# Final normalisation split over Scalar, GpSimd and Vector, with Sqrt table preloads and filler matmuls before the last statistics

A Trainium2 kernel in raw Bass, reviewed for correctness before it was run.

## The reference

~~~python
import jax, jax.numpy as jnp
from jax import lax
import numpy as np
D_MODEL = 1024
BATCH = 1
SEQ = 512
DEPTH = 2
GRID_W = 64
CTX_LEN = 256
N_Q_HEADS = 8
N_KV_HEADS = 2
GROUP = N_Q_HEADS // N_KV_HEADS
HEAD_DIM = 64
ATTN_WIDTH = N_Q_HEADS * HEAD_DIM
KV_WIDTH = N_KV_HEADS * HEAD_DIM
CONV_WIDTH = D_MODEL - ATTN_WIDTH
IN_WIDTH = ATTN_WIDTH + 2 * KV_WIDTH + 2 * CONV_WIDTH
CONV_KERNEL = 31
CONV_PAD = CONV_KERNEL // 2
WINDOW = 128
BLOCK_Q = 128
SPAN = BLOCK_Q + 2 * WINDOW
D_FF = -(-8 * D_MODEL // (3 * 256)) * 256
ROPE_BASE = 10000.0
ROPE_HALF = HEAD_DIM // 2
ROPE_FREQS = HEAD_DIM // 4
EPS = 1e-6
NEG_INF = -1e30
SCALE = HEAD_DIM ** -0.5
kernel_name = "hybrid_swa_conformer_dit"
def rmsnorm(x, g):
    xf = x.astype(jnp.float32)
    y = xf * lax.rsqrt(jnp.mean(xf * xf, axis=-1, keepdims=True) + EPS)
    return (y * g.astype(jnp.float32)).astype(x.dtype)
def layernorm(x, g, b):
    xf = x.astype(jnp.float32)
    mu = jnp.mean(xf, axis=-1, keepdims=True)
    var = jnp.mean(jnp.square(xf - mu), axis=-1, keepdims=True)
    y = (xf - mu) * lax.rsqrt(var + EPS)
    return (y * g.astype(jnp.float32) + b.astype(jnp.float32)).astype(x.dtype)
def modulate(h, shift, scale):
    return h * (1 + scale) + shift
def axial_angles(n_tokens):
    rows = n_tokens // GRID_W
    r = jnp.broadcast_to(jnp.arange(rows, dtype=jnp.float32)[:, None], (rows, GRID_W)).reshape(-1)
    col = jnp.broadcast_to(jnp.arange(GRID_W, dtype=jnp.float32)[None, :], (rows, GRID_W)).reshape(-1)
    freqs = ROPE_BASE ** (-jnp.arange(ROPE_FREQS, dtype=jnp.float32) / ROPE_FREQS)
    return r[:, None] * freqs, col[:, None] * freqs
def rope_1d(x, ang):
    cos = jnp.cos(ang)[:, None, :].astype(x.dtype)
    sin = jnp.sin(ang)[:, None, :].astype(x.dtype)
    x1, x2 = x[..., :ROPE_FREQS], x[..., ROPE_FREQS:]
    return jnp.concatenate([x1 * cos - x2 * sin, x1 * sin + x2 * cos], axis=-1)
def rope_2d(x, ang_r, ang_c):
    return jnp.concatenate([rope_1d(x[..., :ROPE_HALF], ang_r), rope_1d(x[..., ROPE_HALF:], ang_c)], axis=-1)
def split_in(p):
    q = p[..., :ATTN_WIDTH]
    k = p[..., ATTN_WIDTH:ATTN_WIDTH + KV_WIDTH]
    v = p[..., ATTN_WIDTH + KV_WIDTH:ATTN_WIDTH + 2 * KV_WIDTH]
    u = p[..., ATTN_WIDTH + 2 * KV_WIDTH:]
    return q, k, v, u
def latent_attention(q, k, v, k_ctx, v_ctx, sink):
    B, N = q.shape[0], q.shape[1]
    L = k_ctx.shape[1]
    nb = N // BLOCK_Q
    qb = q.reshape(B, nb, BLOCK_Q, N_KV_HEADS, GROUP, HEAD_DIM)
    pad = ((0, 0), (WINDOW, WINDOW), (0, 0), (0, 0))
    kp = jnp.pad(k, pad)
    vp = jnp.pad(v, pad)
    idx = jnp.arange(nb)[:, None] * BLOCK_Q + jnp.arange(SPAN)[None, :]
    kb = kp[:, idx]
    vb = vp[:, idx]
    qpos = jnp.arange(nb)[:, None] * BLOCK_Q + jnp.arange(BLOCK_Q)[None, :]
    kpos = idx - WINDOW
    valid = ((jnp.abs(qpos[:, :, None] - kpos[:, None, :]) <= WINDOW)
             & (kpos[:, None, :] >= 0) & (kpos[:, None, :] < N))
    s_loc = jnp.einsum('bnqhgd,bnkhd->bnhgqk', qb, kb).astype(jnp.float32) * SCALE
    s_loc = jnp.where(valid[None, :, None, None], s_loc, NEG_INF)
    s_ctx = jnp.einsum('bnqhgd,bchd->bnhgqc', qb, k_ctx).astype(jnp.float32) * SCALE
    s_sink = jnp.broadcast_to(sink.astype(jnp.float32).reshape(N_KV_HEADS, GROUP, 1, 1),
                              (B, nb, N_KV_HEADS, GROUP, BLOCK_Q, 1))
    p = jax.nn.softmax(jnp.concatenate([s_loc, s_ctx, s_sink], axis=-1), axis=-1).astype(v.dtype)
    o = (jnp.einsum('bnhgqk,bnkhd->bnqhgd', p[..., :SPAN], vb)
         + jnp.einsum('bnhgqc,bchd->bnqhgd', p[..., SPAN:SPAN + L], v_ctx))
    return o.reshape(B, N, ATTN_WIDTH)
def context_attention(q_c, k_c, v_c, sink):
    B, L = q_c.shape[0], q_c.shape[1]
    qg = q_c.reshape(B, L, N_KV_HEADS, GROUP, HEAD_DIM)
    s = jnp.einsum('bqhgd,bkhd->bhgqk', qg, k_c).astype(jnp.float32) * SCALE
    s_sink = jnp.broadcast_to(sink.astype(jnp.float32).reshape(N_KV_HEADS, GROUP, 1, 1),
                              (B, N_KV_HEADS, GROUP, L, 1))
    p = jax.nn.softmax(jnp.concatenate([s, s_sink], axis=-1), axis=-1)[..., :L].astype(v_c.dtype)
    o = jnp.einsum('bhgqk,bkhd->bqhgd', p, v_c)
    return o.reshape(B, L, ATTN_WIDTH)
def conv_module(u, w_dw, b_dw, ln_g, ln_b):
    z = u[..., :CONV_WIDTH] * jax.nn.sigmoid(u[..., CONV_WIDTH:])
    z = lax.conv_general_dilated(z, w_dw[:, None, :], window_strides=(1,),
                                 padding=((CONV_PAD, CONV_PAD),),
                                 dimension_numbers=('NWC', 'WIO', 'NWC'),
                                 feature_group_count=CONV_WIDTH) + b_dw
    return jax.nn.silu(layernorm(z, ln_g, ln_b))
def merge_groups(a_out, cv_out, g_a, g_c, w_o):
    return jnp.concatenate([rmsnorm(a_out, g_a), rmsnorm(cv_out, g_c)], axis=-1) @ w_o
def swiglu(h, w_gu, w_dn):
    gu = h @ w_gu
    return (jax.nn.silu(gu[..., :D_FF]) * gu[..., D_FF:]) @ w_dn
def setup_inputs(seed: int = 0) -> dict:
    key = jax.random.key(seed)
    ks = jax.random.split(key, 20)
    f32 = jnp.float32
    nrm = lambda k, shape, s: jax.random.normal(k, shape, f32) * s
    return {
        "x": nrm(ks[0], (BATCH, SEQ, D_MODEL), 1.0),
        "c": nrm(ks[1], (BATCH, D_MODEL), 1.0),
        "ctx": nrm(ks[2], (BATCH, CTX_LEN, D_MODEL), 1.0),
        "c_ctx": nrm(ks[3], (D_MODEL,), 1.0),
        "w_ada": nrm(ks[4], (DEPTH, D_MODEL, 6 * D_MODEL), D_MODEL ** -0.5),
        "b_ada": nrm(ks[5], (DEPTH, 6 * D_MODEL), 0.02),
        "g_mix": 1.0 + nrm(ks[6], (DEPTH, D_MODEL), 0.05),
        "w_in": nrm(ks[7], (DEPTH, D_MODEL, IN_WIDTH), D_MODEL ** -0.5),
        "attn_sink": nrm(ks[8], (DEPTH, N_Q_HEADS), 1.0),
        "w_dw": nrm(ks[9], (DEPTH, CONV_KERNEL, CONV_WIDTH), CONV_KERNEL ** -0.5),
        "b_dw": nrm(ks[10], (DEPTH, CONV_WIDTH), 0.02),
        "ln_g": 1.0 + nrm(ks[11], (DEPTH, CONV_WIDTH), 0.05),
        "ln_b": nrm(ks[12], (DEPTH, CONV_WIDTH), 0.02),
        "g_attn_out": 1.0 + nrm(ks[13], (DEPTH, ATTN_WIDTH), 0.05),
        "g_conv_out": 1.0 + nrm(ks[14], (DEPTH, CONV_WIDTH), 0.05),
        "w_out": nrm(ks[15], (DEPTH, D_MODEL, D_MODEL), D_MODEL ** -0.5),
        "g_ffn": 1.0 + nrm(ks[16], (DEPTH, D_MODEL), 0.05),
        "w_gate_up": nrm(ks[17], (DEPTH, D_MODEL, 2 * D_FF), D_MODEL ** -0.5),
        "w_down": nrm(ks[18], (DEPTH, D_FF, D_MODEL), D_FF ** -0.5),
        "g_final": 1.0 + nrm(ks[19], (D_MODEL,), 0.05),
    }
def reference(x, c, ctx, c_ctx, w_ada, b_ada, g_mix, w_in, attn_sink, w_dw, b_dw, ln_g, ln_b,
              g_attn_out, g_conv_out, w_out, g_ffn, w_gate_up, w_down, g_final):
    B, N = x.shape[0], x.shape[1]
    L = ctx.shape[1]
    ang_r, ang_c = axial_angles(N)
    silu_c = jax.nn.silu(c)
    silu_cc = jax.nn.silu(c_ctx)
    for l in range(DEPTH):
        last = l == DEPTH - 1
        mod = (silu_c @ w_ada[l] + b_ada[l])[:, None, :]
        sh1, sc1, gt1, sh2, sc2, gt2 = jnp.split(mod, 6, axis=-1)
        mod_c = silu_cc @ w_ada[l] + b_ada[l]
        csh1, csc1, cgt1, csh2, csc2, cgt2 = jnp.split(mod_c, 6, axis=-1)
        h = modulate(rmsnorm(x, g_mix[l]), sh1, sc1)
        hc = modulate(rmsnorm(ctx, g_mix[l]), csh1, csc1)
        q, k, v, u = split_in(h @ w_in[l])
        q = rope_2d(q.reshape(B, N, N_Q_HEADS, HEAD_DIM), ang_r, ang_c)
        k = rope_2d(k.reshape(B, N, N_KV_HEADS, HEAD_DIM), ang_r, ang_c)
        v = v.reshape(B, N, N_KV_HEADS, HEAD_DIM)
        if last:
            kv_c = hc @ w_in[l][:, ATTN_WIDTH:ATTN_WIDTH + 2 * KV_WIDTH]
            k_c, v_c = kv_c[..., :KV_WIDTH], kv_c[..., KV_WIDTH:]
        else:
            q_c, k_c, v_c, u_c = split_in(hc @ w_in[l])
        k_c = k_c.reshape(B, L, N_KV_HEADS, HEAD_DIM)
        v_c = v_c.reshape(B, L, N_KV_HEADS, HEAD_DIM)
        a_out = latent_attention(q, k, v, k_c, v_c, attn_sink[l])
        cv_out = conv_module(u, w_dw[l], b_dw[l], ln_g[l], ln_b[l])
        x = x + gt1 * merge_groups(a_out, cv_out, g_attn_out[l], g_conv_out[l], w_out[l])
        h2 = modulate(rmsnorm(x, g_ffn[l]), sh2, sc2)
        x = x + gt2 * swiglu(h2, w_gate_up[l], w_down[l])
        if not last:
            a_c = context_attention(q_c.reshape(B, L, N_Q_HEADS, HEAD_DIM), k_c, v_c, attn_sink[l])
            cv_c = conv_module(u_c, w_dw[l], b_dw[l], ln_g[l], ln_b[l])
            ctx = ctx + cgt1 * merge_groups(a_c, cv_c, g_attn_out[l], g_conv_out[l], w_out[l])
            hc2 = modulate(rmsnorm(ctx, g_ffn[l]), csh2, csc2)
            ctx = ctx + cgt2 * swiglu(hc2, w_gate_up[l], w_down[l])
    return rmsnorm(x, g_final)
_drawn_inputs = setup_inputs
def setup_inputs(seed=0):
    import zlib
    import numpy as np
    out = dict(_drawn_inputs(seed))
    spreads = {}
    factors = {'attn_sink': 8.0, 'b_dw': 3.931, 'ln_b': 5.275}
    for name, (base, spread) in spreads.items():
        noise = np.random.default_rng([zlib.crc32(name.encode()), seed]).standard_normal(out[name].shape)
        drawn = base * np.exp(spread * noise) if base else spread * noise
        out[name] = __import__('jax').numpy.asarray(drawn.astype(out[name].dtype))
    for name, factor in factors.items():
        out[name] = (out[name] * factor).astype(out[name].dtype)
    return out
~~~

## The kernel before

This version passed the check below.

Parts that the change does not touch are left out, as marked.

~~~python
import math
from contextlib import ExitStack
import numpy as np
import concourse.bass as bass
from concourse import mybir
F32, F32R, BF16 = mybir.dt.float32, mybir.dt.float32r, mybir.dt.bfloat16
ALU, ACT, AX = mybir.AluOpType, mybir.ActivationFunctionType, mybir.AxisListType
P = 128
D = 1024
DT = D // P
DEPTH = 2
N, L = 512, 256
T = N + L
TB, NB, LB = T // P, N // P, L // P
HEADS, KV, HD = 8, 2, 64
GRP = HEADS // KV
AW = HEADS * HD
CW = D - AW
CT = CW // P
TAPS = 31
PAD = TAPS // 2
HC = N + 2
HW = HC + L + 2
D_FF = 2816
FT = D_FF // P
CHUNKS = (8, 8, 6)
GRID_W, FREQS = 64, HD // 4
EPS = 1e-6
SCALE = HD ** -0.5
MASKED = -1e30
MODS = 6
AG = 3
AGW = MODS * D // AG
CC = N + PAD
ZW = PAD + N + PAD + L + PAD + 3
SH = 4
TG = -(-TAPS // SH)
QC = P // SH
RW = CC + L + SH * (TG - 1) + 2
# ... lines 40 to 44 left out
LAYER_COLS = n_
OFF["g_final"], OFF["cond"] = DEPTH * LAYER_COLS, DEPTH * LAYER_COLS + DT
COLS = DEPTH * LAYER_COLS + DT + 2 * DT
PHASES = [("u", 4, 8), ("qkv", 3, 8), ("ob", 2, 8), ("oa", 2, 8)]
for c_, k_ in enumerate(CHUNKS):
    PHASES += [(f"gu{c_}", k_, 8), (f"dn{c_}", 4, k_)]
PAIRS_OF = {name_: pairs_ for name_, pairs_, _ in PHASES}
FIRST, USES = {}, {}
# ... lines 53 to 58 left out
PAIRS = n_
KTILES = [k for _l in range(DEPTH) for _n, pairs, k in PHASES for _p in range(pairs)]
KEY_TILES = [[(0, 1, 4, 5)], [(0, 2, 4), (1, 5)], [(1, 3, 5), (2, 4)], [(2, 3, 4, 5)], [(4, 5)], [(4, 5)]]
MASK_AT = [(1, 1, 2), (0, 0, 2), (0, 0, 2), (0, 0, 1)]
def key_columns(tokens, tiles):
    if tiles == (0, 1, 4, 5):
        return tokens.rearrange("p (a c) -> p a c", c=2 * P)[:, 0:3:2, :]
# ... lines 66 to 79 left out
def hybrid_backbone(nc, xT, params, w_ada, w_conv, w_mix, w_out, w_gu, w_dn0, w_dn1, w_dn2,
                    rope, ident_in, masks_in, out):
    with ExitStack() as ctx:
        def sb(name, shape, dt=F32):
            return ctx.enter_context(nc.sbuf_tensor(name, shape, dt))
        def sem(name):
            return ctx.enter_context(nc.semaphore(name))
# ... lines 87 to 93 left out
        with ExitStack() as s:
            ada_sum_ctx = s.enter_context(nc.sbuf_tensor("ada_sum_context", [P, AGW], F32))
# ... lines 96 to 119 left out
        per_tok = sb("per_tok", [P, 2, TB])
        mx = sb("row_max", [P, 4])
        marks = sb("marks", [P, 2])
        nmax = sb("neg_max", [P, 4])
        nsink = sb("nsink", [P, DEPTH, HEADS])
        esink = sb("esink", [P, 4])
        psums = sb("psums", [P, 4])
        eps = sb("eps", [P, 1])
        sum_mark = sb("sum_mark", [P, 1])
        with ExitStack() as h_scope:
            hH = h_scope.enter_context(nc.sbuf_tensor("h_high", [P, DT, HW], F32R))
            hL = h_scope.enter_context(nc.sbuf_tensor("h_low", [P, DT, HW], F32R))
            with ExitStack() as s:
                z = s.enter_context(nc.sbuf_tensor("z_padded", [P, CT, ZW], F32))
                cv = s.enter_context(nc.sbuf_tensor("conv", [P, CT, T], F32))
                K2 = s.enter_context(nc.sbuf_tensor("k_stacked", [P, KV, 2, T], F32R))
                Q2 = s.enter_context(nc.sbuf_tensor("q_stacked", [P, HEADS, T], F32R))
            with ExitStack() as s:
                conv_high = s.enter_context(nc.sbuf_tensor("conv_high", [P, CT, ZW], F32R))
                conv_low = s.enter_context(nc.sbuf_tensor("conv_low", [P, CT, T], F32R))
                s.enter_context(nc.sbuf_tensor("gap_k_stacked", [P, KV * 2 * T], F32))
                attn_high = s.enter_context(nc.sbuf_tensor("attn_high", [P, CT, T], F32R))
                attn_low = s.enter_context(nc.sbuf_tensor("attn_low", [P, CT, T], F32R))
            with ExitStack() as s:
                s.enter_context(nc.sbuf_tensor("gap_z_conv", [P, CT * (ZW + T)], F32))
                s.enter_context(nc.sbuf_tensor("gap_k", [P, KV * 2 * T + HEADS * T - 2 * SH * RW], F32))
                zr = [s.enter_context(nc.sbuf_tensor(f"z_shifted{j}", [P, SH, RW], F32)) for j in range(2)]
            with ExitStack() as s:
                ada_first = [s.enter_context(nc.sbuf_tensor(f"ada_first{j}", [P, AGW], F32)) for j in range(DT - 1)]
            with ExitStack() as s:
                s.enter_context(nc.sbuf_tensor("gap_conv", [P, CT * (ZW + T)], F32))
                ada_in_u = s.enter_context(nc.sbuf_tensor("ada_in_u", [P, AGW], F32))
            with ExitStack() as s:
                s.enter_context(nc.sbuf_tensor("gap_ff", [P, 2 * max(CHUNKS) * T], F32))
                ada_in_ff = s.enter_context(nc.sbuf_tensor("ada_in_ff", [P, AGW], F32))
            with ExitStack() as s:
                aH = s.enter_context(nc.sbuf_tensor("ff_high", [P, max(CHUNKS), T], F32R))
                aL = s.enter_context(nc.sbuf_tensor("ff_low", [P, max(CHUNKS), T], F32R))
        with ExitStack() as s:
            prob = s.enter_context(nc.sbuf_tensor("prob", [P, 3, 5 * P], F32))
            V = s.enter_context(nc.sbuf_tensor("v_tokens", [P, TB, KV * HD], F32))
            s.enter_context(nc.sbuf_tensor("gap", [P, CT * HW - 5 * P * 3 - TB * KV * HD], F32))
            aT = s.enter_context(nc.sbuf_tensor("attn_out", [P, CT, T], F32))
            s.enter_context(nc.sbuf_tensor("gap2", [P, CT * (HW - T)], F32))
            PT = s.enter_context(nc.sbuf_tensor("probT", [P, 2, 5, GRP, P], F32))
        bank = ctx.enter_context(nc.psum_tensor("banks", [P, 8, 512], F32))
        wide = bank[:].rearrange("p b n -> p (b n)")
        ADA, SMALL, BC, PTB = 4, 5, 6, 4
# ... lines 168 to 197 left out
        s_ok, max_ok, exp_ok, prob_ok = sem("scores_done"), sem("max_ready"), sem("exp_ready"), sem("prob_ready")
        row_ok, sink_ok, recip_ok = sem("row_max_ready"), sem("sink_added"), sem("inv_sum_ready")
        pt_ps, pt_ok = sem("prob_transposed"), sem("probT_ready")
        pv_ok, a_ok = sem("pv_done"), sem("attn_group_ready")
        dev_ok = sem("conv_deviation_squared")
        ln_d, ln_y, ln_s = sem("conv_centred"), sem("conv_scaled"), sem("conv_silu_done")
        conv_sum, conv_hi, conv_lo = sem("conv_sum_ready"), sem("conv_high_ready"), sem("conv_low_ready")
        an_ok = sem("attn_normalised")
        ff_high, ff_low = sem("ff_high_ready"), sem("ff_low_ready")
        y_ok = sem("out_tile_ready")
        dve_self, pool_self = sem("dve_self"), sem("pool_self")
        def col(name, i, layer=0):
            o = (layer * LAYER_COLS if name not in ("g_final", "cond") else 0) + OFF[name] + i
            return par[:, o:o + 1]
        def streams(context):
            return [(0, N, 0)] + ([(N, T, 1)] if context else [])
        def hcols(a, b):
            return slice(a, b) if a < N else slice(a + HC - N, b + HC - N)
        def mod_cols(context):
# ... lines 217 to 227 left out
        STATS = [(l, s) for l in range(DEPTH) for s in ("n1", "mean", "var", "cn", "an", "n2")] + [(DEPTH, "n1")]
# ... lines 229 to 245 left out
        ADA_IN = {(0, "u"): 1, (0, "qkv"): 2, (0, "gu0"): 3, (0, "gu1"): 4, (0, "dn1"): 5}
        ON_PE = ("u", "qkv")
        SUM_IN, TURN_IN = {(0, "dn0"): 3, (0, "dn1"): 4, (0, "gu2"): 5}, {(0, "qkv"): 1}
        def units_before(unit):
            return DT * (unit[0] - 3) + unit[1]
        def gates_before(layer, where):
            return layer * (CT + FT) + (CT if where == "gu" else 0)
        def ada_units(layer, name, block):
            if (layer, name) not in ADA_IN:
                return []
            blocks = 2 * PAIRS_OF[name]
            at = (0, 1, 1, 2, 2, 3, 3, 4) if name == "qkv" else [blocks // DT * k for k in range(DT)]
            return [(ADA_IN[layer, name], k) for k in range(DT) if at[k] == block]
        V_TILE, LAST_Q = 4, 5
        ROPE_INDEX = {0: 0, 1: 1, 2: 2, 3: 3, LAST_Q: 4}
        ADA_PLACES, uses, last_use = {}, [0, 0], [(ada_mm, DT), (ada_mm, DT)]
        for g in range(1, 2 * AG):
            for k in range(DT):
                place = k % 2
                uses[place] += 1
                second = {ADA_IN[0, "u"]: ada_in_u[:], ADA_IN[0, "qkv"]: ada_in_qkv}.get(g, ada_in_ff[:])
                tile = second if place else ada_raw[:]
                ADA_PLACES[g, k] = (tile, ada_in[place], 16 * uses[place], last_use[place])
                last_use[place] = (ada_mm, g * DT + k + 1) if g < 3 else (ada_read, units_before((g, k)) + 1)
        for k in range(DT):
            ADA_PLACES[0, k] = (ada_first[k][:] if k < DT - 1 else ada_raw[:], first_in[k], 16, None)
        CONV_AFTER = {("u", 6): 1, ("u", 7): 2, ("qkv", 0): 3}
        block = ctx.enter_context(nc.Block())
        @block.sync
        def _(sp):
            sp.dma_start(par[:], params).then_inc(par_in, 16)
            def load_ada(unit):
                tile, landed, _, free = ADA_PLACES[unit]
                if free:
                    sp.wait_ge(*free)
                if unit == (ADA_IN[0, "qkv"], 1):
                    sp.wait_ge(conv_mm, CT - 1)
                sp.dma_start(tile, w_ada[unit[0], unit[1]]).then_inc(landed, 16)
            def load_first(j):
                sp.dma_start(raw[j][:].rearrange("p k m -> p (k m)"), w_mix[0, j, 0]).then_inc(raw_in[j], 16)
            for k in range(DT):
                sp.dma_start(x[:, k, :], xT[k]).then_inc(x_in[k], 16)
            sp.dma_start(ident[:], ident_in).then_inc(const_in, 16)
            sp.dma_start(act_out[:, 0:2 * P], masks_in).then_inc(mask_in, 16)
            for k in range(DT):
                load_ada((0, k))
                if k == DT - 3:
                    load_first(0)
            load_first(1)
            sp.dma_start(cosT[:], rope[0]).then_inc(rope_in, 16)
            sp.dma_start(sinT[:], rope[1]).then_inc(rope_in, 16)
            for layer in range(DEPTH):
                for name, pairs, ktiles in PHASES:
# ... lines 299 to 305 left out
                    if (layer, name) in ADA_IN:
                        late = []
                        for i in range(pairs):
                            for j in range(2):
                                if base + i > 0:
                                    sp.wait_ge(w_low, 2 * (base + i) + j - 1)
                                    load_block(i, j)
                                for u in late:
                                    load_ada(u)
                                late = ada_units(layer, name, 2 * i + j)
                        for u in late:
                            load_ada(u)
                    else:
                        with sp.Fori(0, pairs) as i:
                            for j in range(2):
                                sp.wait_ge(w_low, i * 2 + (2 * base + j - 1))
                                load_block(i, j)
            for k in range(DT):
                sp.wait_ge(y_ok, k + 1)
                sp.dma_start(out[k], x[:, k, 0:N]).then_inc(y_out, 16)
            sp.wait_ge(y_out, 16 * DT)
        @block.tensor
        def _(pe):
            mm = nc.tensor.matmul
            def ada_unit(unit):
                k = unit[1]
                tile, landed, count, _ = ADA_PLACES[unit]
                pe.wait_ge(landed, count)
                for q in range(4):
                    last = mm(bank[32 * q:32 * q + 32, ADA, :], cond[:, k, :], tile[:, 512 * q:512 * q + 512],
# ... lines 336 to 360 left out
            def stat_broadcast(key, blocks):
# ... lines 362 to 365 left out
                else:
# ... lines 367 to 369 left out
                    if key[1] == "an":
                        pe.wait_ge(rs_ok, rs_index[key[0], "cn"] + 1)
                    place = sq[0] if key[1] == "var" else scratch
                    lat, con = place[:, 0:N], place[:, N:T]
# ... lines 374 to 396 left out
            def conv_tile(layer, k):
# ... lines 398 to 401 left out
                if k == 1:
                    pe.wait_ge(rs_ok, rs_index[layer, "n1"] + 1)
                else:
                    pe.wait_ge(conv_ok, (CT - 1) * layer + k - 1)
# ... lines 406 to 459 left out
            def attention(layer, blocks):
# ... lines 461 to 503 left out
                def values(q, m):
                    g, b, keys = qs[q]
                    n = group_index[layer, q]
                    if m == 0:
                        pe.wait_ge(pt_ok, GRP * (n + 1))
                        if q == 0:
                            pe.wait_ge(rs_ok, rs_index[layer, "var"] + 1)
                        if n >= 2:
                            pe.wait_ge(a_ok, n - 1)
# ... lines 513 to 534 left out
                    if n + 4 < len(order):
                        scores(n + 4)
                    if n >= GRP:
                        q = n // GRP - 1
                        for m in range(len(qs[q][2])):
                            if m * GRP // len(qs[q][2]) == n % GRP:
                                values(q, m)
                for m in range(len(qs[-1][2])):
                    values(len(qs) - 1, m)
            pe.wait_ge(consts, 5)
            pe.wait_ge(cond_ok, 1)
            def keep_busy(n):
                for _ in range(n):
                    mm(bank[:, 3, 0:2 * P], ones[:], cond[:].rearrange("p k v -> p (k v)"), start=True, stop=True)
            for k in range(DT):
                ada_unit((0, k))
                if k == 2:
                    stat_tokens((0, "n1"), TB)
                elif k == 4:
                    stat_broadcast((0, "n1"), TB)
                else:
                    keep_busy(3)
            pe.wait_ge(const_in, 16)
            ada_turn(0)
# ... lines 559 to 581 left out
                attention(layer, blocks)
                stat_tokens((layer, "cn"), blocks)
                out_phase(layer, "ob", blocks)
                out_phase(layer, "oa", blocks)
                pe.wait_ge(sh_ok, 2 * layer + 2)
                for c, tiles in enumerate(CHUNKS):
                    phase(layer, f"gu{c}", DT, hH, hL, mod_cols(context), (h_ok, h_index[layer, "n2"]) if c == 0 else None,
                          (layer, "n2") if c == 0 else None, blocks)
                    phase(layer, f"dn{c}", tiles, aH, aL, tok_cols(context, False), (ff_low, layer * FT + sum(CHUNKS[:c])))
            stat_tokens((DEPTH, "n1"), NB)
            stat_broadcast((DEPTH, "n1"), NB)
        @block.scalar
        def _(act):
            f = nc.scalar.activation
            def split_high(layer, name, i, j):
                step = 4 if name in ("oa", "ob") else 2
                done = 2 * USES[layer, name] + (2 * j + 2 if step == 4 else j + 1)
                act.wait_ge(gemm, i * step + done)
                act.wait_ge(raw_in[j], i * 16 + 16 * (FIRST[layer, name] + 2))
                k = ktiles_after(layer, name, i)
                f(wH[j][:, 0:k, :], raw[j][:, 0:k, :], ACT.Copy).then_inc(w_high, 1)
            def first_high(j):
                act.wait_ge(raw_in[j], 16)
                f(wH[j][:], raw[j][:], ACT.Copy).then_inc(w_high, 1)
            def square(series, layer, k, src):
                n = sq_index[layer, series] + k
# ... lines 608 to 611 left out
            def root(key, blocks):
                act.wait_ge(tok_mm, root_index[key] + 1)
                f(per_tok[:, 0, 0:blocks], bank[:, SMALL, 0:blocks], ACT.Sqrt, bias=eps[:]).then_inc(tok_root, 1)
            def copy_root(key, width):
                act.wait_ge(bc_ok, stat_index[key] + 1)
                to = sq[1] if key[1] == "var" else rs
                f(to[:, 0:width], wide[:, 512 * BC:512 * BC + width], ACT.Copy).then_inc(rs_ok, 1)
            def high(k, src, scales):
                for a, b, scale in scales:
# ... lines 621 to 626 left out
            def ada_rows(g):
                act.wait_ge(ada_mm, DT * min(g + 1, 3) + max(g - 2, 0))
                if g == 1:
                    act.wait_ge(z_ok, CT)
                f(ada_row[g], bank[:, ADA, :], ACT.Copy).then_inc(ada_rowed, 1)
            def ada_after(layer, name):
                if (layer, name) in ADA_IN and name in ON_PE:
# ... lines 634 to 638 left out
            def q_high(layer, t, width):
                head, j = 2 * (ROPE_INDEX[t] - 1), t % 2
                act.wait_ge(r_ok, 5 * layer + ROPE_INDEX[t] + 1)
                f(Q2[0:HD, head, 0:width], tmp[j][0:HD, 0:width], ACT.Copy)
                f(Q2[HD:P, head + 1, 0:width], tmp[j][HD:P, 0:width], ACT.Copy).then_inc(qk_high, 1)
            def conv_norm(layer, n, width):
                if n in (20, 21):
# ... lines 646 to 652 left out
                elif n in (12, 13, 14, 15):
                    k = n - 12
                    f(conv_high[:, k, 0:width], cv[:, k, 0:width], ACT.Copy, scale=col("g_conv", k, layer)).then_inc(conv_hi, 1)
            def attention(layer, width):
                qs = queries(layer)
                order = [(q, i) for q in range(len(qs)) for i in range(GRP)]
                unit0 = GRP * group_index[layer, 0]
                def exponential(n):
# ... lines 661 to 667 left out
                    f(esink[:, c:c + 1], col("sink", qs[q][0] * GRP + i, layer), ACT.Exp,
                      bias=nmax[:, c:c + 1]).then_inc(exp_ok, 1)
                def prob_turned(n):
                    u, (q, i) = unit0 + n, order[n]
# ... lines 672 to 674 left out
                    w = len(qs[q][2])
                    act.wait_ge(pt_ps, u + 1)
                    f(PT[:, group % 2, 0:w, i % 2 * 2 + i // 2, :],
                      wide[:, 512 * PTB:512 * PTB + P * w].rearrange("p (k q) -> p k q", k=w), ACT.Copy).then_inc(pt_ok, 1)
                for n in range(-3, len(order)):
                    if n >= 0:
                        prob_turned(n)
                    if n + 3 < len(order):
                        exponential(n + 3)
                    if n == -2:
                        act.wait_ge(v_tr, layer + 1)
                        f(V[:], wide[:, 512 * PTB:512 * PTB + T].rearrange("p (t c) -> p t c", t=TB), ACT.Copy)\
                            .then_inc(v_ready, 1)
                    if n >= 0:
                        conv_norm(layer, n, width)
            act.wait_ge(par_in, 16)
            act.wait_ge(consts, 5)
            f(cond[:, :, 0:2], par[:, OFF["cond"]:OFF["cond"] + 2 * DT].rearrange("p (k v) -> p k v", v=2),
              ACT.Silu).then_inc(cond_ok, 1)
            for k in range(DT):
                act.wait_ge(x_in[k], 16)
# ... lines 696 to 698 left out
            act.wait_ge(mask_in, 16)
            f(maskb[:].rearrange("p m t -> p (m t)"), act_out[:, 0:2 * P], ACT.Copy).then_inc(casts_ok, 1)
            act.wait_ge(casts_ok, 1)
            root((0, "n1"), TB)
# ... lines 703 to 710 left out
            for layer in range(DEPTH):
# ... lines 712 to 716 left out
                for i in range(PAIRS_OF["u"]):
# ... lines 718 to 724 left out
                    for a, b, v in streams(context):
                        last = f(act_out[:, a:b], tmp[1][:, a:b], ACT.Sigmoid, bias=shifted[:, 1, v:v + 1])
                    last.then_inc(gate_ok, 1)
                ada_after(layer, "u")
                conv_copy(layer, 2, width)
# ... lines 730 to 752 left out
                for k in range(CT):
                    act.wait_ge(ln_y, CT * layer + k + 1)
                    f(cv[:, k, 0:width], z[:, k, 0:width], ACT.Silu, bias=col("ln_b", k, layer),
                      scale=col("ln_g", k, layer)).then_inc(ln_s, 1)
                act.wait_ge(slot_free[0], USES[layer, "qkv"] + 3)
                for a, b, v in streams(True):
# ... lines 759 to 767 left out
                for t in range(DT):
# ... lines 769 to 772 left out
                    if t == 5:
                        for k in range(CT):
                            act.wait_ge(an_ok, CT * layer + k + 1)
                            f(attn_high[:, k, 0:width], aT[:, k, 0:width], ACT.Copy).then_inc(high_ok, 1)
                for t in range(DT):
                    if t % 2:
# ... lines 779 to 781 left out
                        shift_high(layer, 3)
                    high(t, x[:, t, :], gains(layer, 1, context, t))
                    square("oa", layer, t, x[:, t, 0:width])
                root((layer, "n2"), blocks)
                act.wait_ge(slot_free[1], USES[layer, "gu0"])
                copy_root((layer, "n2"), width)
                for c, tiles in enumerate(CHUNKS):
                    gu, dn = f"gu{c}", f"dn{c}"
                    ff = layer * FT + sum(CHUNKS[:c])
                    def gu_pair(i, first=False):
                        split_high(layer, gu, i, 0)
                        act.wait_ge(slot_free[0], i + (USES[layer, gu] + 1))
                        for a, b, v in streams(context):
                            last = f(act_out[:, a:b], tmp[0][:, a:b], ACT.Silu, bias=shifted[:, 0, v:v + 1])
                        last.then_inc(gate_ok, 1)
                        if first and (layer, gu) in SUM_IN:
                            ada_rows(SUM_IN[layer, gu])
                        split_high(layer, gu, i, 1)
                        act.wait_ge(ff_ok, i + (ff + 1))
                        f(aH[:, i, 0:width], tmp[1][:, 0:width], ACT.Copy).then_inc(ff_high, 1)
                    gu_pair(0, first=True)
                    with act.Fori(1, tiles - 1) as i:
                        gu_pair(i)
                    gu_pair(tiles - 1)
                    def dn_pair(i, more=True, first=False):
                        for j in range(2):
                            if more:
                                split_high(layer, dn, i, j)
                            if first and j == 0 and (layer, dn) in SUM_IN:
                                ada_rows(SUM_IN[layer, dn])
                            if c == 2:
                                n, t = sq_index[layer, "dn2"], i * 2 + j
                                act.wait_ge(slot_free[j], i + (USES[layer, dn] + 1))
# ... lines 815 to 824 left out
                        shift_high(layer + 1, 0)
                    if c < 2:
                        dn_pair(0, first=True)
                        with act.Fori(1, PAIRS_OF[dn] - 1) as i:
                            dn_pair(i)
                    else:
                        for i in range(PAIRS_OF[dn] - 1):
                            dn_pair(i)
                    dn_pair(PAIRS_OF[dn] - 1, more=(layer, c) != (DEPTH - 1, 2))
            root((DEPTH, "n1"), NB)
        @block.vector
        def _(dve):
            chain = Chain(dve, dve_self)
            tt, stt, ts = nc.vector.tensor_tensor, nc.vector.scalar_tensor_tensor, nc.vector.tensor_scalar
            def f32(ap):
                return ap.bitcast(F32)
            def split_low(layer, name, i, j):
                dve.wait_ge(w_high, i * 2 + (2 * FIRST[layer, name] + j + 3))
                k = ktiles_after(layer, name, i)
                tt(wL[j][:, 0:k, :], raw[j][:, 0:k, :], f32(wH[j][:, 0:k, :]), ALU.subtract).then_inc(w_low, 1)
            def add_square(series, layer, k, width):
# ... lines 846 to 850 left out
                else:
                    nc.vector.tensor_copy(ssum[:, 0:width], sq[n % 2][:, 0:width]).then_inc(sq_used, 1)
            def sum_done(series, layer, tiles):
                dve.wait_ge(sq_used, sq_index[layer, series] + tiles)
                nc.vector.tensor_copy(marks[:, 0:1], ssum[:, 0:1]).then_inc(sum_ok, 1)
            def diagonal(key, blocks):
# ... lines 857 to 875 left out
            def scale_product(slot, context):
                src, like = product(slot, context)
                nc.vector.tensor_copy(shifted[:, slot, :], shift_cols(slot))
                tt(like(tmp[slot]), src, like(rs), ALU.mult).then_inc(slot_free[slot], 1)
            def ada_columns(g):
                layer, gg = g // AG, g % AG
# ... lines 882 to 900 left out
            def ada_multiply(unit):
# ... lines 902 to 914 left out
                last.then_inc(ada_read, 1)
            def update(layer, slot, use, gate, t, context):
                dve.wait_ge(slot_free[slot], use)
                for a, b, v in streams(context):
# ... lines 919 to 1042 left out
            for layer in range(DEPTH):
# ... lines 1044 to 1117 left out
                for t in range(DT):
# ... lines 1119 to 1123 left out
                    if t == 4:
                        dve.wait_ge(bc_ok, stat_index[layer, "an"] + 1)
                        for k in range(CT):
                            stt(out=aT[:, k, 0:width], in0=aT[:, k, 0:width], scalar=col("g_attn", k, layer),
                                in1=wide[:, 512 * BC:512 * BC + width], op0=ALU.mult, op1=ALU.mult).then_inc(an_ok, 1)
                    if t == 6:
                        for k in range(CT):
# ... lines 1131 to 1148 left out
                diagonal((layer, "n2"), blocks)
                dve.wait_ge(rs_ok, rs_index[layer, "n2"] + 1)
                for c, tiles in enumerate(CHUNKS):
                    gu, dn = f"gu{c}", f"dn{c}"
                    ff = layer * FT + sum(CHUNKS[:c])
                    def gu_pair(i):
                        dve.wait_ge(gemm, i * 2 + (2 * USES[layer, gu] + 1))
                        scale_product(0, context)
# ... lines 1157 to 1163 left out
                        dve.wait_ge(slot_free[1], i + (USES[layer, gu] + 1))
                        dve.wait_ge(gate_ok, i + (gates_before(layer, "gu") + sum(CHUNKS[:c]) + 1))
                        for a, b, v in streams(context):
                            last = stt(out=tmp[1][:, a:b], in0=tmp[1][:, a:b], scalar=shifted[:, 1, v:v + 1],
                                       in1=act_out[:, a:b], op0=ALU.add, op1=ALU.mult)
                        last.then_inc(ff_ok, 1)
                        dve.wait_ge(ff_high, i + (ff + 1))
                        tt(aL[:, i, 0:width], tmp[1][:, 0:width], f32(aH[:, i, 0:width]), ALU.subtract).then_inc(ff_low, 1)
                        dve.wait_ge(ff_low, i + (ff + 1))
                    apart = tiles - 1 if (layer, gu) in ADA_IN else 1
# ... lines 1174 to 1181 left out
                    def dn_pair(i, more=True):
                        for j in range(2):
# ... lines 1184 to 1191 left out
                            if c == 2:
                                if layer + 1 < DEPTH:
                                    dve.wait_ge(high_ok, t + (h_index[layer + 1, "n1"] + 1))
                                    for a, b, v in streams(True):
                                        last = stt(out=hL[:, t, hcols(a, b)], in0=x[:, t, a:b],
# ... lines 1197 to 1211 left out
                            ada_columns(SUM_IN[layer, dn])
                    if apart < PAIRS_OF[dn] - 1:
                        with dve.Fori(apart, PAIRS_OF[dn] - 1) as i:
                            dn_pair(i)
                    dn_pair(PAIRS_OF[dn] - 1, more=(layer, c) != (DEPTH - 1, 2))
                    if c == 2:
                        sum_done("dn2", layer, DT)
            diagonal((DEPTH, "n1"), NB)
            dve.wait_ge(bc_ok, stat_index[DEPTH, "n1"] + 1)
            for k in range(DT):
                stt(out=x[:, k, 0:N], in0=x[:, k, 0:N], scalar=col("g_final", k), in1=wide[:, 512 * BC:512 * BC + N],
                    op0=ALU.mult, op1=ALU.mult).then_inc(y_ok, 1)
        @block.gpsimd
        def _(pool):
            chain = Chain(pool, pool_self)
            nc.gpsimd.memset(cond[:], 0.0).then_inc(consts, 1)
            nc.gpsimd.memset(eps[:], EPS).then_inc(consts, 1)
            nc.gpsimd.memset(ones[:], 1.0).then_inc(consts, 1)
            nc.gpsimd.memset(pick[:], 0.0).then_inc(consts, 1)
            pool.wait_ge(consts, 4)
            for v in range(2):
                nc.gpsimd.memset(pick[:, v, v:v + 1], 1.0)
            nc.gpsimd.memset(mean_col[:, 0:1], 1.0 / D)
            nc.gpsimd.memset(mean_col[:, 1:2], 1.0 / CW).then_inc(consts, 1)
            def load_conv(layer, k):
                pool.dma_start(wD[:, k % 2].rearrange("p g m -> p (g m)"), w_conv[layer, k]).then_inc(wd_in[k % 2], 16)
            def shift_z(layer, k):
                if k == 1:
                    pool.wait_ge(zpad, layer + 1)
                pool.wait_ge(z_ok, CT * layer + k + 1)
                if k >= 3:
                    pool.wait_ge(conv_mm, (CT - 1) * layer + k - 2)
                elif layer == 0:
                    pool.wait_ge(ada_mm, DT)
                else:
                    pool.wait_ge(gemm, 2 * USES[layer, "u"])
                w = (CC + L if layer == 0 else N) + SH * (TG - 1)
                for q in range(SH):
                    for c in range(SH):
                        pool.dma_start(zr[k % 2][QC * c:QC * c + QC, q, 0:w], z[QC * q:QC * q + QC, k, c:c + w])\
                            .then_inc(zr_in[k % 2], 16)
            pool.wait_ge(par_in, 16)
            for layer in range(DEPTH):
                if layer:
                    pool.wait_ge(gemm, 2 * USES[layer, "u"])
                else:
                    pool.wait_ge(ada_mm, DT)
                for a, b in [(0, PAD), (PAD + N, PAD + CC + 2 * layer), (PAD + CC + L, ZW)][:3 - layer]:
                    last = nc.gpsimd.memset(z[:, :, a:b], 0.0)
                last.then_inc(zpad, 1)
                if layer:
                    pool.wait_ge(ada_mm, 3 * DT + 3)
                for k in (1, 2):
                    load_conv(layer, k)
# ... lines 1266 to 1269 left out
                w = T if layer == 0 else N
                pool.wait_ge(conv0_ok, layer + 1)
                pool.wait_ge(conv_ok, (CT - 1) * layer + 1)
                chain.link(nc.gpsimd.tensor_tensor(ssum[:, 0:w], cv[:, 0, 0:w], cv[:, 1, 0:w], ALU.add))
                pool.wait_ge(conv_ok, (CT - 1) * layer + 2)
                chain.link(nc.gpsimd.tensor_tensor(ssum[:, 0:w], ssum[:, 0:w], cv[:, 2, 0:w], ALU.add))
                pool.wait_ge(conv_ok, (CT - 1) * layer + 3)
                nc.gpsimd.tensor_tensor(ssum[:, 0:w], ssum[:, 0:w], cv[:, 3, 0:w], ALU.add).then_inc(conv_sum, 1)
                def sum_squares(series):
                    n = sq_index[layer, series]
                    pool.wait_ge(sq_ok, n + 2)
                    nc.gpsimd.tensor_tensor(ssum[:, 0:w], sq[n % 2][:, 0:w], sq[(n + 1) % 2][:, 0:w], ALU.add)\
                        .then_inc(sq_used, 2)
                    for k in (2, 3):
                        pool.wait_ge(sq_ok, n + k + 1)
                        pool.wait_ge(sq_used, n + k)
                        nc.gpsimd.tensor_tensor(ssum[:, 0:w], ssum[:, 0:w], sq[(n + k) % 2][:, 0:w], ALU.add)\
                            .then_inc(sq_used, 1)
                    pool.wait_ge(sq_used, n + 4)
                    nc.gpsimd.tensor_copy(sum_mark[:], ssum[:, 0:1]).then_inc(conv_sum, 1)
                pool.wait_ge(bc_ok, stat_index[layer, "mean"] + 1)
                pool.wait_ge(dev_ok, CT * layer + 2)
                chain.link(nc.gpsimd.tensor_tensor(ssum[:, 0:w], cv[:, 0, 0:w], cv[:, 1, 0:w], ALU.add))
                pool.wait_ge(dev_ok, CT * layer + 3)
                chain.link(nc.gpsimd.tensor_tensor(ssum[:, 0:w], ssum[:, 0:w], cv[:, 2, 0:w], ALU.add))
                pool.wait_ge(dev_ok, CT * layer + 4)
                nc.gpsimd.tensor_tensor(ssum[:, 0:w], ssum[:, 0:w], cv[:, 3, 0:w], ALU.add).then_inc(conv_sum, 1)
                pool.wait_ge(rs_ok, rs_index[layer, "var"] + 1)
                for k in range(CT):
                    nc.gpsimd.tensor_tensor(z[:, k, 0:w], z[:, k, 0:w], sq[1][:, 0:w], ALU.mult).then_inc(ln_y, 1)
                pool.wait_ge(tok_mm, root_index[layer, "var"] + 1)
                sum_squares("cn")
                for t in range(DT):
                    pool.wait_ge(slot_free[t % 2], USES[layer, "ob"] + t // 2 + 1)
                    nc.gpsimd.tensor_tensor(x[:, t, 0:w], x[:, t, 0:w], tmp[t % 2][:, 0:w], ALU.add).then_inc(x_added, 1)
def ktiles_after(layer, name, i):
    p = FIRST[layer, name] + (i if isinstance(i, int) else 0) + 1
    return KTILES[min(p, PAIRS - 1)] if isinstance(i, int) else KTILES[FIRST[layer, name]]
def weight_blocks(w, outs, k_tiles):
    blocks = np.stack([np.concatenate([w[:, P * k:P * k + P, o:o + P] for k in ks], axis=2)
                       for o, ks in zip(outs, k_tiles)], axis=1)
    layers, n = blocks.shape[:2]
    return np.ascontiguousarray(blocks.reshape(layers, n // 2, 2, P, -1).transpose(0, 2, 1, 3, 4))
def conv_blocks(w):
    taps = np.zeros((DEPTH, TG * SH, CW), np.float32)
# ... lines 1315 to 1333 left out
def kernel(**inputs):
# ... lines 1335 to 1367 left out
    args = {n: nc.dram_tensor(f"in_{n}", v.shape, mybir.dt.from_np(v.dtype), kind="ExternalInput").ap()
            for n, v in arrays.items()}
    out = nc.dram_tensor("out_yT", (DT, P, N), F32, kind="ExternalOutput").ap()
# ... lines 1371 to 1375 left out
~~~

## The change

The change shortens the tail of the kernel, where the final RMS norm was applied to all eight tiles by the Vector engine alone. Tiles 0 and 1 are now multiplied by `g_final` on Scalar while the statistics are still being formed, then by the broadcast inverse root on GpSimd, which reads a copy of it in `rs`. Dummy `ACT.Sqrt` activations into `spare` move the table switch off the critical path, and `keep_busy` matmuls keep the Tensor engine's clock up before the last two statistic steps. The output DMAs are interleaved to match when the two engines finish.

~~~diff
--- before.py
+++ after.py
@@ -125,8 +125,9 @@
         esink = sb("esink", [P, 4])
         psums = sb("psums", [P, 4])
         eps = sb("eps", [P, 1])
         sum_mark = sb("sum_mark", [P, 1])
+        spare = sb("spare_root", [P, 1])
         with ExitStack() as h_scope:
             hH = h_scope.enter_context(nc.sbuf_tensor("h_high", [P, DT, HW], F32R))
             hL = h_scope.enter_context(nc.sbuf_tensor("h_low", [P, DT, HW], F32R))
             with ExitStack() as s:
@@ -203,9 +204,10 @@
         ln_d, ln_y, ln_s = sem("conv_centred"), sem("conv_scaled"), sem("conv_silu_done")
         conv_sum, conv_hi, conv_lo = sem("conv_sum_ready"), sem("conv_high_ready"), sem("conv_low_ready")
         an_ok = sem("attn_normalised")
         ff_high, ff_low = sem("ff_high_ready"), sem("ff_low_ready")
-        y_ok = sem("out_tile_ready")
+        y_ok, y_pool = sem("out_tile_ready"), sem("out_tile_ready_by_pool")
+        g_ok = sem("out_tile_gained")
         dve_self, pool_self = sem("dve_self"), sem("pool_self")
         def col(name, i, layer=0):
             o = (layer * LAYER_COLS if name not in ("g_final", "cond") else 0) + OFF[name] + i
             return par[:, o:o + 1]
@@ -256,8 +258,9 @@
             blocks = 2 * PAIRS_OF[name]
             at = (0, 1, 1, 2, 2, 3, 3, 4) if name == "qkv" else [blocks // DT * k for k in range(DT)]
             return [(ADA_IN[layer, name], k) for k in range(DT) if at[k] == block]
         V_TILE, LAST_Q = 4, 5
+        BY_POOL = (0, 1)
         ROPE_INDEX = {0: 0, 1: 1, 2: 2, 3: 3, LAST_Q: 4}
         ADA_PLACES, uses, last_use = {}, [0, 0], [(ada_mm, DT), (ada_mm, DT)]
         for g in range(1, 2 * AG):
             for k in range(DT):
@@ -319,11 +322,14 @@
                         with sp.Fori(0, pairs) as i:
                             for j in range(2):
                                 sp.wait_ge(w_low, i * 2 + (2 * base + j - 1))
                                 load_block(i, j)
-            for k in range(DT):
-                sp.wait_ge(y_ok, k + 1)
+            for n, k in enumerate(k for k in range(DT) if k not in BY_POOL):
+                sp.wait_ge(y_ok, n + 1)
                 sp.dma_start(out[k], x[:, k, 0:N]).then_inc(y_out, 16)
+                if n % 3 == 2:
+                    sp.wait_ge(y_pool, n // 3 + 1)
+                    sp.dma_start(out[BY_POOL[n // 3]], x[:, BY_POOL[n // 3], 0:N]).then_inc(y_out, 16)
             sp.wait_ge(y_out, 16 * DT)
         @block.tensor
         def _(pe):
             mm = nc.tensor.matmul
@@ -540,13 +546,13 @@
                             if m * GRP // len(qs[q][2]) == n % GRP:
                                 values(q, m)
                 for m in range(len(qs[-1][2])):
                     values(len(qs) - 1, m)
-            pe.wait_ge(consts, 5)
-            pe.wait_ge(cond_ok, 1)
             def keep_busy(n):
                 for _ in range(n):
                     mm(bank[:, 3, 0:2 * P], ones[:], cond[:].rearrange("p k v -> p (k v)"), start=True, stop=True)
+            pe.wait_ge(consts, 5)
+            pe.wait_ge(cond_ok, 1)
             for k in range(DT):
                 ada_unit((0, k))
                 if k == 2:
                     stat_tokens((0, "n1"), TB)
@@ -587,9 +593,11 @@
                 for c, tiles in enumerate(CHUNKS):
                     phase(layer, f"gu{c}", DT, hH, hL, mod_cols(context), (h_ok, h_index[layer, "n2"]) if c == 0 else None,
                           (layer, "n2") if c == 0 else None, blocks)
                     phase(layer, f"dn{c}", tiles, aH, aL, tok_cols(context, False), (ff_low, layer * FT + sum(CHUNKS[:c])))
+            keep_busy(5)
             stat_tokens((DEPTH, "n1"), NB)
+            keep_busy(4)
             stat_broadcast((DEPTH, "n1"), NB)
         @block.scalar
         def _(act):
             f = nc.scalar.activation
@@ -680,8 +688,10 @@
                     if n >= 0:
                         prob_turned(n)
                     if n + 3 < len(order):
                         exponential(n + 3)
+                    if n + 3 == len(order):
+                        f(spare[:], eps[:], ACT.Sqrt)
                     if n == -2:
                         act.wait_ge(v_tr, layer + 1)
                         f(V[:], wide[:, 512 * PTB:512 * PTB + T].rearrange("p (t c) -> p t c", t=TB), ACT.Copy)\
                             .then_inc(v_ready, 1)
@@ -787,23 +797,25 @@
                 copy_root((layer, "n2"), width)
                 for c, tiles in enumerate(CHUNKS):
                     gu, dn = f"gu{c}", f"dn{c}"
                     ff = layer * FT + sum(CHUNKS[:c])
-                    def gu_pair(i, first=False):
+                    def gu_pair(i, first=False, last=False):
                         split_high(layer, gu, i, 0)
                         act.wait_ge(slot_free[0], i + (USES[layer, gu] + 1))
                         for a, b, v in streams(context):
-                            last = f(act_out[:, a:b], tmp[0][:, a:b], ACT.Silu, bias=shifted[:, 0, v:v + 1])
-                        last.then_inc(gate_ok, 1)
+                            gate = f(act_out[:, a:b], tmp[0][:, a:b], ACT.Silu, bias=shifted[:, 0, v:v + 1])
+                        gate.then_inc(gate_ok, 1)
+                        if last:
+                            f(spare[:], eps[:], ACT.Sqrt)
                         if first and (layer, gu) in SUM_IN:
                             ada_rows(SUM_IN[layer, gu])
                         split_high(layer, gu, i, 1)
                         act.wait_ge(ff_ok, i + (ff + 1))
                         f(aH[:, i, 0:width], tmp[1][:, 0:width], ACT.Copy).then_inc(ff_high, 1)
                     gu_pair(0, first=True)
                     with act.Fori(1, tiles - 1) as i:
                         gu_pair(i)
-                    gu_pair(tiles - 1)
+                    gu_pair(tiles - 1, last=c == 2)
                     def dn_pair(i, more=True, first=False):
                         for j in range(2):
                             if more:
                                 split_high(layer, dn, i, j)
@@ -830,9 +842,12 @@
                     else:
                         for i in range(PAIRS_OF[dn] - 1):
                             dn_pair(i)
                     dn_pair(PAIRS_OF[dn] - 1, more=(layer, c) != (DEPTH - 1, 2))
+            for k in BY_POOL:
+                f(x[:, k, 0:N], x[:, k, 0:N], ACT.Copy, scale=col("g_final", k)).then_inc(g_ok, 1)
             root((DEPTH, "n1"), NB)
+            copy_root((DEPTH, "n1"), N)
         @block.vector
         def _(dve):
             chain = Chain(dve, dve_self)
             tt, stt, ts = nc.vector.tensor_tensor, nc.vector.scalar_tensor_tensor, nc.vector.tensor_scalar
@@ -1217,9 +1232,9 @@
                     if c == 2:
                         sum_done("dn2", layer, DT)
             diagonal((DEPTH, "n1"), NB)
             dve.wait_ge(bc_ok, stat_index[DEPTH, "n1"] + 1)
-            for k in range(DT):
+            for k in (k for k in range(DT) if k not in BY_POOL):
                 stt(out=x[:, k, 0:N], in0=x[:, k, 0:N], scalar=col("g_final", k), in1=wide[:, 512 * BC:512 * BC + N],
                     op0=ALU.mult, op1=ALU.mult).then_inc(y_ok, 1)
         @block.gpsimd
         def _(pool):
@@ -1301,8 +1316,12 @@
                 sum_squares("cn")
                 for t in range(DT):
                     pool.wait_ge(slot_free[t % 2], USES[layer, "ob"] + t // 2 + 1)
                     nc.gpsimd.tensor_tensor(x[:, t, 0:w], x[:, t, 0:w], tmp[t % 2][:, 0:w], ALU.add).then_inc(x_added, 1)
+            pool.wait_ge(rs_ok, rs_index[DEPTH, "n1"] + 1)
+            for n, k in enumerate(BY_POOL):
+                pool.wait_ge(g_ok, n + 1)
+                nc.gpsimd.tensor_tensor(x[:, k, 0:N], x[:, k, 0:N], rs[:, 0:N], ALU.mult).then_inc(y_pool, 1)
 def ktiles_after(layer, name, i):
     p = FIRST[layer, name] + (i if isinstance(i, int) else 0) + 1
     return KTILES[min(p, PAIRS - 1)] if isinstance(i, int) else KTILES[FIRST[layer, name]]
 def weight_blocks(w, outs, k_tiles):
~~~

## The check

The check is the build for the chip, then a run in the instruction-level simulator with its race detector on. The run must end, and the outputs must be finite and agree with the reference within bounds. The ways it can end:

A. it passes
B. a data race: two accesses to the same memory (SBUF, PSUM or DRAM) that nothing orders, a PSUM bank conflict among them
C. a semaphore race: a wait that different increments can meet, or an increment or clear that is not ordered with a wait and can change what the wait sees
D. deadlock or hang: instructions wait on each other for ever, whether the build finds the cycle, the simulator stops, or the run times out
E. NaN or inf turns up in an output or on the way
F. wrong values: finite, but they differ from the reference by more than the check allows
G. a read of memory that was never written or still holds another tile's data, or an access out of bounds
H. the build refuses the kernel: no space, an operand or instruction that the hardware rules do not allow, or a check of the builder such as low-precision accumulation
I. the chip stops the program with an error

## The review, before the run

**Output tiles 0 and 1.** Scalar writes `x[:, k, 0:N]` in place. The same engine's earlier `dn2` squares read these tiles, so it was already ordered after the Vector update of `x`. In layer 1 the Vector branch that rereads `x` for `hL` is guarded by `if layer + 1 < DEPTH`, and its last loop skips `BY_POOL`. GpSimd waits `g_ok` at n + 1, and SP waits `y_pool` before each DMA. No unordered pair is visible.

**Counts.** Vector raises `y_ok` six times, for k = 2..7, and SP waits 1..6 in the same order. After n = 2 it waits `y_pool` >= 1 and sends tile 0. After n = 5 it waits 2 and sends tile 1. Six plus two DMAs give 128, which is `16 * DT`.

**Deadlock.** Scalar runs two copies without waits, then `root`, then `copy_root`. PE waits for the sum, then for the diagonal, then raises `bc_ok`. Nothing waits backwards on `y_pool` or `g_ok`. No cycle.

**`rs` reuse.** The new `copy_root((DEPTH, "n1"), N)` overwrites `rs`, last read by Vector in layer 1's gate/up products. Those precede `diagonal((DEPTH, "n1"), NB)`, which feeds PE and then `bc_ok`, so the overwrite is ordered. GpSimd waits `rs_index[DEPTH, "n1"] + 1`. The table is in omitted lines. `STATS` holds that key, and a filter on the statistic's name would keep it as the last entry. A filter by layer would raise a KeyError at build.

**Bank 6.** After `bc_ok`, Scalar's `copy_root` and Vector's first `stt` both read `wide[:, 512 * BC: ...]` with nothing between them. The Trainium skill's PSUM page says two engines reading one bank and quadrant at once collide on silicon. The bytes are only read, so an access-based race detector has no hazard. One that also counts reads against reads by bank would reject the kernel here. This place deserves the least trust.

**Bank 3.** `keep_busy(5)` follows the last `dn2` matmul with no wait, while Vector may still be reading slot 1. If slots are two banks each, slot 1 is banks 2 and 3. Layer 1 has no context, and `dn` uses `tok_cols(context, False)`, without the two shift columns. That is 512 columns, exactly one bank, so bank 3 should be idle. The gate/up readers of bank 3 are covered because `dn2` reuses slot 1 only after it was freed. A 256 + 256 layout would make this a race, and the omitted column helper decides it. `keep_busy(4)` follows `stat_tokens`, which needs the sum of all squares, so by then every product has been read.

**Filler operands.** `ones` and `cond` were awaited through `consts` and `cond_ok`. Their later reuse is not visible, but named scopes elsewhere hold the aliased buffers.

**`spare`.** Only Scalar writes it and nobody reads it. Its four writes are separated by waits that depend on later Scalar increments. `eps` is covered by `consts`. A Sqrt without bias has precedent in the bias-free `ACT.Silu` for `cond`. It comes after the last `exponential`, at n + 3 == len(order), and a value of about 1e-3 is finite.

**Local name.** `gu_pair` gains a parameter `last`, and the old local is renamed `gate`, so `gate.then_inc(gate_ok, 1)` still signals once per pair. The `Fori` body passes the default False.

**Space.** `spare` is a tensor of four bytes per partition, allocated before the aliased scopes that follow it. Those all shift together, so their relative overlaps hold. Overflow needs a previously full memory.

**Numerics.** `(x * g) * rs` against the old product differs by fp32 rounding only. A Copy with a column `scale` is already used for `conv_high`. The squares feeding the root are taken before the gain is applied, so the statistic is not polluted.

A 0.64, B 0.26, C 0.01, D 0.01, E 0.01, F 0.02, G 0.01, H 0.04, I 0.00

Forecast: A

## The result

The version failed with a data race.

~~~text
PsumBankConflict: PSUM bank conflict (core 0): Activation READ(banks) and the earlier DVE READ(banks) both use PSUM bank 6, partitions 0-31, and nothing orders them: the earlier instruction is DVE instruction #1549 and engine Activation is only synchronized with DVE instructions through #1543. Two engines may not access one 2048-byte PSUM bank within the same 32-partition quadrant at the same time, reads included and whether or not their bytes overlap (here partitions 0-127 on DVE and 0-127 on Activation): the bank is one single-ported RAM per partition and the hardware does not arbitrate. On trn2 the NEFF runs to completion and NRT reports TRAINIUM_NC_ERROR_TYPE_PSUM_COLLISION (NRT_EXEC_COMPLETED_WITH_ERR, code 1004), a colliding read can return corrupted data and a colliding Activation or DVE write is mostly dropped; measured for every pairing of a PE write, an Activation read or write and a DVE read or write in one block, clean across quadrants and across banks. Order the two with a semaphore wait, or put them on different banks. (neuron-cc's scheduler fences such pairs, in a pass concourse does not run; Tile serializes the accesses to each PSUM bank.)
Prior Instruction I-11554 : DVE TensorScalarPtr out=[dt.float32@x_set+5376:[[6144, 128], [1, 512]]] in=[dt.float32@x_set+5376:[[6144, 128], [1, 512]], dt.float32@par_set+253:[[270, 128], [1, 1]], dt.float32@banks_set+3072:[[4096, 128], [1, 512]]] op0=AluOpType.mult reverse0=False op1=AluOpType.mult reverse1=False apply_transpose=False is_tensor_scalar_addr=False is_scalar_tensor_tensor=True is_tensor_tensor_scan=False negate_second_output=False  update:S[out_tile_ready]++1
Current Instruction I-8367 : ACT Activation wait:S[stat_broadcast_done]>=13 out=[dt.float32@inv_root_set:[[768, 128], [1, 512]]] in=[dt.float32@banks_set+3072:[[4096, 128], [1, 512]], 0, 1, 0] func=ActivationFunctionType.Copy  update:S[inv_root_ready]++1
~~~

## The repair

A later version passed the same check. Against the failing version:

~~~diff
--- before.py
+++ after.py
@@ -200,19 +200,19 @@
         row_ok, sink_ok, recip_ok = sem("row_max_ready"), sem("sink_added"), sem("inv_sum_ready")
         pt_ps, pt_ok = sem("prob_transposed"), sem("probT_ready")
         pv_ok, a_ok = sem("pv_done"), sem("attn_group_ready")
         dev_ok = sem("conv_deviation_squared")
         ln_d, ln_y, ln_s = sem("conv_centred"), sem("conv_scaled"), sem("conv_silu_done")
         conv_sum, conv_hi, conv_lo = sem("conv_sum_ready"), sem("conv_high_ready"), sem("conv_low_ready")
         an_ok = sem("attn_normalised")
         ff_high, ff_low = sem("ff_high_ready"), sem("ff_low_ready")
         y_ok, y_pool = sem("out_tile_ready"), sem("out_tile_ready_by_pool")
-        g_ok = sem("out_tile_gained")
+        g_ok, bc_again = sem("out_tile_gained"), sem("final_root_broadcast_again")
         dve_self, pool_self = sem("dve_self"), sem("pool_self")
         def col(name, i, layer=0):
             o = (layer * LAYER_COLS if name not in ("g_final", "cond") else 0) + OFF[name] + i
             return par[:, o:o + 1]
         def streams(context):
             return [(0, N, 0)] + ([(N, T, 1)] if context else [])
         def hcols(a, b):
             return slice(a, b) if a < N else slice(a + HC - N, b + HC - N)
         def mod_cols(context):
@@ -592,18 +592,19 @@
                 pe.wait_ge(sh_ok, 2 * layer + 2)
                 for c, tiles in enumerate(CHUNKS):
                     phase(layer, f"gu{c}", DT, hH, hL, mod_cols(context), (h_ok, h_index[layer, "n2"]) if c == 0 else None,
                           (layer, "n2") if c == 0 else None, blocks)
                     phase(layer, f"dn{c}", tiles, aH, aL, tok_cols(context, False), (ff_low, layer * FT + sum(CHUNKS[:c])))
             keep_busy(5)
             stat_tokens((DEPTH, "n1"), NB)
             keep_busy(4)
             stat_broadcast((DEPTH, "n1"), NB)
+            mm(bank[:, BC + 1, 0:N], ones[:], scratch[:, 0:N], start=True, stop=True).then_inc(bc_again, 1)
         @block.scalar
         def _(act):
             f = nc.scalar.activation
             def split_high(layer, name, i, j):
                 step = 4 if name in ("oa", "ob") else 2
                 done = 2 * USES[layer, name] + (2 * j + 2 if step == 4 else j + 1)
                 act.wait_ge(gemm, i * step + done)
                 act.wait_ge(raw_in[j], i * 16 + 16 * (FIRST[layer, name] + 2))
                 k = ktiles_after(layer, name, i)
@@ -840,19 +841,20 @@
                         with act.Fori(1, PAIRS_OF[dn] - 1) as i:
                             dn_pair(i)
                     else:
                         for i in range(PAIRS_OF[dn] - 1):
                             dn_pair(i)
                     dn_pair(PAIRS_OF[dn] - 1, more=(layer, c) != (DEPTH - 1, 2))
             for k in BY_POOL:
                 f(x[:, k, 0:N], x[:, k, 0:N], ACT.Copy, scale=col("g_final", k)).then_inc(g_ok, 1)
             root((DEPTH, "n1"), NB)
-            copy_root((DEPTH, "n1"), N)
+            act.wait_ge(bc_again, 1)
+            f(rs[:, 0:N], bank[:, BC + 1, 0:N], ACT.Copy).then_inc(rs_ok, 1)
         @block.vector
         def _(dve):
             chain = Chain(dve, dve_self)
             tt, stt, ts = nc.vector.tensor_tensor, nc.vector.scalar_tensor_tensor, nc.vector.tensor_scalar
             def f32(ap):
                 return ap.bitcast(F32)
             def split_low(layer, name, i, j):
                 dve.wait_ge(w_high, i * 2 + (2 * FIRST[layer, name] + j + 3))
                 k = ktiles_after(layer, name, i)
~~~

## Which parts matter

Each of these was run through the same check:

- only the part of the repair at lines 209 to 209 (from `g_ok = sem("out_tile_gained")`) of the failing version: failed with a data race, as before
- the repair without its part at lines 601 to 601 (from `@block.scalar`) of the failing version: deadlocked ("DeadlockException: Deadlock detected! / simulate(): machine quiescent with 6 timeline(s) still parked — deadlock: /   core 0 I-11792: parked on SemWait { wait: SyncWait { sync_type: semaphore, id: 152, ant_name: Some("inv_root_ready"), wait_mode: sem_ge_imm, wait_value: Some(9), wait_reg: None }, receive_overhead_ns: 8 }")
- the repair without its part at lines 849 to 849 (from `copy_root((DEPTH, "n1"), N)`) of the failing version: failed with a data race, as before

## Why

**The fault.** Two engines read PSUM bank 6 after the same event, and nothing orders them against each other. `BC` is 6, so `wide[:, 512 * BC:512 * BC + width]` starts at element 3072 of `banks`. That is the `banks_set+3072` in both instructions of the message.

The Vector engine waits `dve.wait_ge(bc_ok, stat_index[DEPTH, "n1"] + 1)`. It then runs six `stt` instructions with that bank as `in1`, for k = 2 to 7.

The change adds `copy_root((DEPTH, "n1"), N)` at the end of the Scalar stream. That helper waits on the same count, `act.wait_ge(bc_ok, stat_index[key] + 1)`, and copies the same 512 columns into `rs`. `STATS` has 2 × 6 + 1 = 13 entries, so both engines are released when `bc_ok` reaches 13, the value in the message.

**The prior instruction.** It writes `x_set+5376`. One tile of `x` is 768 columns and 5376 = 7 × 768, so this is the `stt` for k = 7, the last of the six. Its scalar, `par_set+253`, agrees: 270 − 24 + 7 = 253.

The tool says Activation is synchronized with Vector only through #1543, and the `stt` is #1549. If the six are numbered in a row they are #1544 to #1549, so none of them is ordered with the copy.

Neither instruction writes the bank. The rule in the message still covers them, "reads included and whether or not their bytes overlap". Before the change the final step printed here had only the Vector reader, so the second reader is new.

**The repair.**
- Line 849 replaces `copy_root` with a wait on `bc_again` and a copy from `bank[:, BC + 1, 0:N]`, which is bank 7. Without this part the run failed with the same race, so it is the line that moves Scalar off bank 6.
- The added matmul on the Tensor engine, at line 601, fills bank 7 and raises `bc_again`. Without it the run deadlocked. Scalar's last statement waits on `bc_again`, and that statement carries the ninth `rs_ok` increment. GpSimd's first wait after its layer loop is for that increment, `inv_root_ready` at 9. GpSimd therefore waits for Scalar, and Scalar waits for a matmul that does not exist.
- Line 209 only creates the semaphore. Alone it left the race as before.

This is a cure and does not merely silence the check. Scalar and Vector now read different banks, and Scalar's read is ordered after the matmul that wrote its bank. The full repair passed, so the second product gave a usable inverse root.

**What has nothing to do with it.** The repair keeps the `spare` Sqrt activations, both `keep_busy` calls, the `BY_POOL` split, the GpSimd products, the `y_pool` DMAs and the renamed `gate`. The repaired version passes with all of them.

**A smaller repair, not run.** Scalar could wait `y_ok` at 6 before `copy_root`. The Vector products do not need the new copy, so no cycle is visible. GpSimd's part would then start only after Vector had finished, which gives up the overlap.

**Not settled.** The message reports missing ordering. It does not say whether the two reads overlapped in simulated time, or whether any value came out wrong.

## On a chip

Yes, it can do harm: both engines are released by the same semaphore count and read one bank over partitions 0-127. The Trainium skill's page "PSUM — Partial Sum Buffer" reports that a ScalarE read with a VectorE read on one bank and quadrant raised the collision error in 20 of 20 executes when the two streams were made to overlap, with status 1004 and mostly wrong data for colliding readers. This kernel itself was not run on a chip.

## The review in hindsight

The review found the cause and chose another letter. It named bank 6, both readers and the missing order, cited the rule that reads collide too, and called this the place of least trust. The step that went wrong is "The bytes are only read, so an access-based race detector has no hazard." That assumed a detector that compares bytes and ignores reads against reads. The check lists a PSUM bank conflict among its data races, and such a conflict is defined by bank and quadrant.

The code settled the rest before any run. `copy_root` and the Vector loop wait for the same `bc_ok` value, and no semaphore runs between the two engines after that. With the rule already on the page, B deserved more than 0.26.

What it concluded about counts, `spare`, `gate` and space stands, since the repaired version keeps those lines and passes. The bank 3 worry also drew no objection there.

## What to carry to other kernels

When a second engine is given a read of a PSUM result that another engine already reads, treat it like a write: two readers on one bank and 32-partition quadrant need a semaphore between them. A shared wait on the producer orders each reader after the producer and leaves the two readers unordered. One way is to give the second reader its own bank with its own completion semaphore, as the repair did. Then check that earlier accesses to that bank are finished before it is filled, and make sure the producer of that bank is added too, or the new wait never ends.
